# Moving the shift2 modulation rows from the start of the kernel into the late two-slot row stream, with new accumulator places, PSUM columns and waits

A Trainium2 kernel in raw Bass, reviewed for correctness before it was run.

## The reference

~~~python
import jax, jax.numpy as jnp
from jax import lax
import numpy as np
D_MODEL = 1024
BATCH = 1
SEQ = 512
DEPTH = 1
N_HEADS = 8
HEAD_DIM = 64
ATTN_WIDTH = N_HEADS * HEAD_DIM
IDX_HEADS = 4
IDX_DIM = 64
TOPK_MAX = 256
Q_BLOCK = 128
POOL_WINDOWS = (2, 4, 8, 16)
POOL_GROUPS = 4
POOL_GROUP_DIM = 128
POOL_WIDTH = POOL_GROUPS * POOL_GROUP_DIM
D_FF = 2816
CONV_WIDTH = 3
EPS = 1e-6
N_MOD = 6
IN_SIZES = (ATTN_WIDTH, ATTN_WIDTH, ATTN_WIDTH,
            IDX_HEADS * IDX_DIM, IDX_DIM, IDX_HEADS,
            POOL_WIDTH,
            D_MODEL, D_MODEL)
IN_TOTAL = sum(IN_SIZES)
kernel_name = "hybrid_dsa_pool_convffn_block"
def split_cols(a, sizes):
    outs = []
    off = 0
    for s in sizes:
        outs.append(a[..., off:off + s])
        off += s
    return outs
def rms_norm(x, g):
    xf = x.astype(jnp.float32)
    y = xf * lax.rsqrt(jnp.mean(xf * xf, axis=-1, keepdims=True) + EPS)
    return (y * g.astype(jnp.float32)).astype(x.dtype)
def modulate(x, g, shift, scale):
    return rms_norm(x, g) * (1.0 + scale[:, None, :]) + shift[:, None, :]
def alibi_slopes(n_heads):
    return 2.0 ** (-8.0 * jnp.arange(1, n_heads + 1, dtype=jnp.float32) / n_heads)
def dsa_sparse_attention(q, k, v, qi, ki, wi):
    B, S, H, Dh = q.shape
    topk = min(TOPK_MAX, S // 4)
    nb = S // Q_BLOCK
    slopes = alibi_slopes(H)
    key_pos = jnp.arange(S, dtype=jnp.int32)
    scale = HEAD_DIM ** -0.5
    def to_blocks(a):
        return a.reshape((B, nb, Q_BLOCK) + a.shape[2:]).swapaxes(0, 1)
    def block_fn(args):
        qb, qib, wib, bidx = args
        qpos = bidx * Q_BLOCK + jnp.arange(Q_BLOCK, dtype=jnp.int32)
        ilog = jnp.einsum('bqhd,bsd->bqhs', qib, ki).astype(jnp.float32)
        iscore = jnp.einsum('bqhs,bqh->bqs', jax.nn.relu(ilog), wib.astype(jnp.float32))
        causal = key_pos[None, :] <= qpos[:, None]
        iscore = jnp.where(causal[None], iscore, -jnp.inf)
        _, sel = lax.top_k(iscore, topk)
        kg = jax.vmap(lambda kk, ii: kk[ii])(k, sel)
        vg = jax.vmap(lambda vv, ii: vv[ii])(v, sel)
        s = jnp.einsum('bqhd,bqkhd->bhqk', qb, kg).astype(jnp.float32) * scale
        dist = (qpos[None, :, None] - sel).astype(jnp.float32)
        s = s - slopes[None, :, None, None] * dist[:, None]
        valid = sel <= qpos[None, :, None]
        s = jnp.where(valid[:, None], s, -jnp.inf)
        p = jax.nn.softmax(s, axis=-1).astype(vg.dtype)
        return jnp.einsum('bhqk,bqkhd->bqhd', p, vg)
    out = lax.map(block_fn, (to_blocks(q), to_blocks(qi), to_blocks(wi),
                             jnp.arange(nb, dtype=jnp.int32)))
    return out.swapaxes(0, 1).reshape(B, S, H, Dh)
def multiscale_pool(u, w_grp, pool_scale):
    B, S, P = u.shape
    uf = u.astype(jnp.float32)
    cs = jnp.pad(jnp.cumsum(uf, axis=1), ((0, 0), (1, 0), (0, 0)))
    t = jnp.arange(S, dtype=jnp.float32)
    groups = []
    for g, w in enumerate(POOL_WINDOWS):
        c_g = cs[:, :, g * POOL_GROUP_DIM:(g + 1) * POOL_GROUP_DIM]
        upper = c_g[:, 1:]
        lower = jnp.pad(c_g, ((0, 0), (w - 1, 0), (0, 0)))[:, :S]
        count = jnp.minimum(t + 1.0, float(w))[None, :, None]
        mean = (upper - lower) / count
        groups.append(mean - uf[:, :, g * POOL_GROUP_DIM:(g + 1) * POOL_GROUP_DIM])
    pooled = jnp.stack(groups, axis=2).astype(u.dtype)
    mixed = jnp.einsum('bsgc,gcd->bsgd', pooled, w_grp).reshape(B, S, P)
    return mixed * pool_scale
def conv_ffn(h, w_up, conv_w, conv_b, w_down):
    S = h.shape[1]
    up = h @ w_up
    padded = jnp.pad(up, ((0, 0), (CONV_WIDTH - 1, 0), (0, 0)))
    y = conv_b + sum(conv_w[j] * padded[:, j:j + S] for j in range(CONV_WIDTH))
    a, b = jnp.split(y, 2, axis=-1)
    return (jax.nn.silu(a) * b) @ w_down
def setup_inputs(seed: int = 0) -> dict:
    key = jax.random.key(seed)
    ks = jax.random.split(key, 20)
    f = jnp.float32
    D = D_MODEL
    nrm = lambda k, shape, fan: jax.random.normal(k, shape, f) * (fan ** -0.5)
    return {
        "x": jax.random.normal(ks[0], (BATCH, SEQ, D), f),
        "c": jax.random.normal(ks[1], (BATCH, D), f),
        "w_ada": nrm(ks[2], (DEPTH, D, N_MOD * D), D) * 0.5,
        "b_ada": jax.random.normal(ks[3], (DEPTH, N_MOD * D), f) * 0.02,
        "norm1_g": 1.0 + 0.05 * jax.random.normal(ks[4], (DEPTH, D), f),
        "w_in": nrm(ks[5], (DEPTH, D, IN_TOTAL), D),
        "q_norm_g": 1.0 + 0.05 * jax.random.normal(ks[6], (DEPTH, HEAD_DIM), f),
        "k_norm_g": 1.0 + 0.05 * jax.random.normal(ks[7], (DEPTH, HEAD_DIM), f),
        "w_attn_br": nrm(ks[8], (DEPTH, ATTN_WIDTH, D), ATTN_WIDTH),
        "w_pool_grp": nrm(ks[9], (DEPTH, POOL_GROUPS, POOL_GROUP_DIM, POOL_GROUP_DIM), POOL_GROUP_DIM),
        "pool_scale": 1.0 + 0.1 * jax.random.normal(ks[10], (DEPTH, POOL_WIDTH), f),
        "w_pool_br": nrm(ks[11], (DEPTH, POOL_WIDTH, D), POOL_WIDTH),
        "w_out": nrm(ks[12], (DEPTH, D, D), D),
        "norm2_g": 1.0 + 0.05 * jax.random.normal(ks[13], (DEPTH, D), f),
        "w_up": nrm(ks[14], (DEPTH, D, 2 * D_FF), D),
        "conv_w": nrm(ks[15], (DEPTH, CONV_WIDTH, 2 * D_FF), CONV_WIDTH),
        "conv_b": jax.random.normal(ks[16], (DEPTH, 2 * D_FF), f) * 0.02,
        "w_down": nrm(ks[17], (DEPTH, D_FF, D), D_FF),
    }
def reference(x, c, w_ada, b_ada, norm1_g, w_in, q_norm_g, k_norm_g, w_attn_br,
              w_pool_grp, pool_scale, w_pool_br, w_out, norm2_g, w_up, conv_w,
              conv_b, w_down):
    B, S, D = x.shape
    for l in range(DEPTH):
        mod = jax.nn.silu(c) @ w_ada[l] + b_ada[l]
        shift1, scale1, gate1, shift2, scale2, gate2 = jnp.split(mod, N_MOD, axis=-1)
        h = modulate(x, norm1_g[l], shift1, scale1)
        proj = h @ w_in[l]
        q, k, v, qi, ki, wi, u_pool, g_attn, g_pool = split_cols(proj, IN_SIZES)
        q = rms_norm(q.reshape(B, S, N_HEADS, HEAD_DIM), q_norm_g[l])
        k = rms_norm(k.reshape(B, S, N_HEADS, HEAD_DIM), k_norm_g[l])
        v = v.reshape(B, S, N_HEADS, HEAD_DIM)
        qi = qi.reshape(B, S, IDX_HEADS, IDX_DIM) * (IDX_DIM ** -0.5)
        wi = wi * (IDX_HEADS ** -0.5)
        attn = dsa_sparse_attention(q, k, v, qi, ki, wi).reshape(B, S, ATTN_WIDTH)
        y_attn = attn @ w_attn_br[l]
        y_pool = multiscale_pool(u_pool, w_pool_grp[l], pool_scale[l]) @ w_pool_br[l]
        merged = jax.nn.sigmoid(g_attn) * y_attn + jax.nn.sigmoid(g_pool) * y_pool
        x = x + gate1[:, None, :] * (merged @ w_out[l])
        h2 = modulate(x, norm2_g[l], shift2, scale2)
        x = x + gate2[:, None, :] * conv_ffn(h2, w_up[l], conv_w[l], conv_b[l], w_down[l])
    return x
_drawn_inputs = setup_inputs
def setup_inputs(seed=0):
    import zlib
    import numpy as np
    out = dict(_drawn_inputs(seed))
    spreads = {}
    factors = {'norm1_g': 3.005,
     'q_norm_g': 8.0,
     'k_norm_g': 8.0,
     'pool_scale': 3.569,
     'norm2_g': 3.736,
     'conv_b': 8.0}
    for name, (base, spread) in spreads.items():
        noise = np.random.default_rng([zlib.crc32(name.encode()), seed]).standard_normal(out[name].shape)
        drawn = base * np.exp(spread * noise) if base else spread * noise
        out[name] = __import__('jax').numpy.asarray(drawn.astype(out[name].dtype))
    for name, factor in factors.items():
        out[name] = (out[name] * factor).astype(out[name].dtype)
    return out
~~~

## The kernel before

This version passed the check below.

Parts that the change does not touch are left out, as marked.

~~~python
from contextlib import ExitStack
import concourse.bass as bass
from concourse import mybir
F32 = mybir.dt.float32
F32R = mybir.dt.float32r
ALU = mybir.AluOpType
ACT = mybir.ActivationFunctionType
AX_X = mybir.AxisListType.X
P = 128
S, D, FF = 512, 1024, 2816
H, HD = 8, 64
IH = 4
TOPK = 128
TAPS = 3
EPS = 1e-6
NT = S // P
KD = D // P
KA = H * HD // P
KF = FF // P
WINDOWS = (2, 4, 8, 16)
PAD = 16
WU = KD * P
C_Q, C_K, C_V, C_QI, C_KI = 0, 512, 1024, 1536, 1792
C_U = C_KI + HD + IH
C_GA, C_GP = C_U + 512, C_U + 512 + D
V_ADA, V_NORM1, V_NORM2, V_POOL, V_Q, V_K, V_END = 0, 48, 56, 64, 68, 69, 70
BIG = 1e32
FUTURE = -3.0e38
TAKEN = -3.4e38
TAKEN_BELOW = -3.2e38
NSTAGE = 3
NRING = 3
NBANK = 3
# ... lines 34 to 37 left out
NPAIRS = offset(NT)
STEPS = NT * H
SLOTS = STEPS + 5
ORDER = (0, 3, 1, 2)
FILLERS = tuple((kind, m + n) for kind, m in (("gp", 2), ("pb", 0), ("gp", 4), ("pb", 2), ("gp", 6), ("pb", 4),
                                              ("pb", 6), ("ga", 0), ("ga", 2)) for n in range(2))
MC, WC = 480, NT * 2 * H
ROW_LOADS = 11
ROW_TURN = {3: 0, 2: 1, 4: 2, 5: 3}
COLUMN_TURN = {3: 0, 4: 1}
FIRST = (("qi", 0), ("qi", 1), ("kw", 0), ("q", 0), ("q", 1), ("q", 2), ("q", 3))
FIRST_AT = (512, 640, 768, 0, 128, 256, 384)
FIRST_BANK = (3, 4, 0, 1, 2, 5, 6)
FIRST_COLUMNS = ((C_Q, 512, 0), (C_QI, 384, 512))
KS = 896
KQ = KD // 2
THREE = ((0, 0), (0, 1), (1, 0))
HALVES = (slice(0, S // 2), slice(S // 2, S))
# ... lines 56 to 65 left out
SOURCES = {
# ... lines 67 to 177 left out
def build_layer(nc, x, c, w_ada, b_ada, norm1_g, w_in, q_norm_g, k_norm_g, w_attn_br, w_pool_grp, pool_scale,
# ... lines 179 to 194 left out
    with ExitStack() as ctx:
# ... lines 196 to 240 left out
        rowsum = arena("rowsum", [P, S], F32, 84)
        ada_first = [arena(f"ada_first{q}", [P, KD, S], F32, (16, 32, 62, 89)[q]) for q in range(KQ)]
        qT = arena("qT", [P, 2, KA, S], F32R, 0)
        kT = arena("kT", [P, 2, KA, S], F32R, 16)
# ... lines 245 to 277 left out
        junk2 = arena("junk2", [P, S], F32, 101)
        xs = arena("xs", [P, 2, D], F32, 48)
        full = arena("full", [P, 2, KD, P], F32, 56)
        merged = arena("merged", [P, 2, KD, S], F32R, 16)
        tga = arena("tga", [P, 4, S], F32, 48)
        msum = arena("msum", [P, 2, S], F32, 84)
        ada_row = [arena(f"ada_row{n}", [P, D], F32, 16 + 4 * n) for n in range(KD)]
        macc_rows = arena("macc_rows", [P, D], F32, 50)
        macc_gain = arena("macc_gain", [P, D], F32, 84)
        ada_mid = [arena(f"ada_mid{n}", [P, 2, D], F32, (88, 56)[n]) for n in range(2)]
        ada_last = [arena(f"ada_last{q}", [P, 2, D], F32, (20, 28, 36, 72)[q]) for q in range(KD // 2)]
        guT = arena("guT", [P, 2, KF, S], F32R, 0)
        ya = arena("ya", [P, 2, S], F32, 88)
        yb = arena("yb", [P, 2, S], F32, 92)
        ost = arena("ost", [P, NT, S], F32, 88)
        banks = [ctx.enter_context(nc.psum_tensor(f"bank{n}", [P, S], F32)) for n in range(8)]
        SC, PT, OB = banks[3:5], banks[5:7], banks[7]
        HEADS = (OB, banks[2])
        SUMS = ((OB, OB), SC)
        TURN = ((SC[1], PT[0]), (PT[1], OB))
        def gate_banks(n):
            return PT if n else (OB, banks[sch.bank[sch.chunk["wo", 1, 2]]])
        def accumulator(j):
            return {3: macc_rows, 4: macc_gain}.get(j, macc)
        def column_bank(j):
            return {3: PT[0], 4: OB}[j]
        def sem(name):
            return ctx.enter_context(nc.semaphore(name))
        rows_in = sem("rows_in")
        x_in = [sem(f"x_in{t}") for t in range(NT)]
        wgrp_in = sem("wgrp_in")
        ada_row_in = [sem(f"ada_row_in{n}") for n in range(KD)]
        ada_mid_in = [sem(f"ada_mid_in{n}") for n in range(2)]
        ada_last_in = [sem(f"ada_last_in{q}") for q in range(KD // 2)]
        ada_in = [[sem(f"ada_in{q}_{half}") for half in range(2)] for q in range(KQ)]
        stage_in = [sem(f"stage_in{n}") for n in range(NSTAGE)]
        stored = [sem(f"stored{n}") for n in range(NT)]
        gate_in = sem("gate_in")
# ... lines 316 to 333 left out
        first_ok = sem("first_ok")
        sums_ok = sem("sums_ok")
        mod_sum = sem("mod_sum")
        first_mod = sem("first_mod")
        row_ok = sem("row_ok")
        col_ok = sem("col_ok")
        mod_col = sem("mod_col")
        mod_ok = sem("mod_ok")
        n_ok = sem("n_ok")
        h_hi = sem("h_hi")
# ... lines 344 to 466 left out
        def _(sp):
            def load_item(n):
                item = sch.items[n]
                if n >= NSTAGE:
                    sp.wait_ge(low, sch.last_use[n - NSTAGE][1])
                slot = stage[:, n % NSTAGE, :]
                kind, w, columns, k0, k1, chunks = item
                if kind == "first":
                    for c0, wide, c in FIRST_COLUMNS:
                        sp.dma_start(slot[:, 0:2 * KS].rearrange("p (k n) -> p k n", n=KS)[:, :, c:c + wide],
                                     weights[w][:, k0:k1, c0:c0 + wide]).then_inc(stage_in[n % NSTAGE], 16)
                    return
                if len(columns) == 2:
                    for part, c0 in enumerate(columns):
                        sp.dma_start(slot[:, part * WU:(part + 1) * WU].rearrange("p (k n) -> p k n", n=P),
                                     weights[w][:, k0:k1, c0:c0 + P]).then_inc(stage_in[n % NSTAGE], 16)
                    return
                c0, = columns
                wide = chunks * P
                sp.dma_start(slot[:, 0:(k1 - k0) * wide].rearrange("p (k n) -> p k n", n=wide),
                             weights[w][:, k0:k1, c0:c0 + wide]).then_inc(stage_in[n % NSTAGE], 16)
            def load_first(q):
                for half in range(2):
                    ks = slice(half * KQ, (half + 1) * KQ)
                    for j in range(2):
                        c0 = j * D + 2 * q * P
                        sp.dma_start(ada_first[q][:, ks, 2 * j * P:2 * (j + 1) * P], ada[:, ks, c0:c0 + 2 * P]
                                     ).then_inc(ada_in[q][half], 16)
            def load_last(q):
                sp.dma_start(ada_last[q][:, :, :], ada[:, 2 * q:2 * q + 2, 5 * D:6 * D]
                             ).then_inc(ada_last_in[q], 16)
            for t in range(NT):
                sp.dma_start(xtok[:, t, :], x[0, t * P:(t + 1) * P, :]).then_inc(x_in[t], 16)
            for r, src in ((V_ADA, b_ada), (V_NORM1, norm1_g), (V_NORM2, norm2_g), (V_POOL, pool_scale)):
                v = src[0].rearrange("(k p) -> k p", p=P)
                sp.dma_start(rows[r:r + v.shape[0], 0, :], v).then_inc(rows_in, 16)
            for r, src in ((V_Q, q_norm_g), (V_K, k_norm_g)):
                for half in range(2):
                    sp.dma_start(rows[r:r + 1, 0, half * HD:(half + 1) * HD], src).then_inc(rows_in, 16)
            taps = conv_w[0].rearrange("j (m p) -> (j m) p", p=P)
            sp.dma_start(rows[:, 1, :], taps[0:P, :]).then_inc(rows_in, 16)
            sp.dma_start(rows[0:TAPS * 2 * KF - P, 2, :], taps[P:TAPS * 2 * KF, :]).then_inc(rows_in, 16)
            sp.dma_start(rows[TAPS * 2 * KF - P:(TAPS + 1) * 2 * KF - P, 2, :],
                          conv_b[0].rearrange("(m p) -> m p", p=P)).then_inc(rows_in, 16)
            def load_row(k):
                if k % 4 == 0:
                    sp.wait_ge(sums_ok, k // 4 + 1)
                sp.dma_start(ada_row[k][:, :], ada[:, k, 3 * D:4 * D]).then_inc(ada_row_in[k], 16)
            for n, item in enumerate(sch.items):
                if n < KQ:
                    load_first(n)
                if n == KQ + 4:
                    sp.wait_ge(sums_ok, KQ - 1)
                    sp.dma_start(wgrp[:, :, :], w_pool_grp[0].rearrange("g c d -> c g d")).then_inc(wgrp_in, 16)
                if item[:3] == ("w", "up", (3 * P, FF + 3 * P)):
                    sp.wait_ge(x2_ok, 2 * NT)
                    sp.dma_start(gate_row[:, :], b_ada[0:1, 5 * D:6 * D].to_broadcast([P, D])).then_inc(gate_in, 16)
                    for q in range(KD // 2):
                        load_last(q)
                load_item(n)
                if n == KQ - 1:
                    for k in range(KD):
                        load_row(k)
            for n in range(2 * NT):
                half, t = divmod(n, NT)
                sp.wait_ge(out_ok, n + 1)
                sp.dma_start(out[0, t * P:(t + 1) * P, half * S:(half + 1) * S], ost[:, t, :]).then_inc(stored[t], 16)
            for t in range(NT):
                sp.wait_ge(stored[t], 32)
        @block.gpsimd
        def _(pool):
            pool.memset(ident[:, :], 0.0).then_inc(consts, 1)
            pool.memset(cap[:, :], -TAKEN_BELOW).then_inc(consts, 1)
            pool.memset(halves[:, :], 0.0).then_inc(consts, 1)
            pool.memset(ones[:, :], 1.0).then_inc(consts, 1)
            pool.memset(eps[:, :], EPS).then_inc(consts, 1)
            pool.memset(cpad[:, :, :], 0.0).then_inc(consts, 1)
            pool.iota(dist[:, :], [[-1, S]], base=(NT - 1) * P, channel_multiplier=1,
                      allow_small_or_imprecise_dtypes=True).then_inc(consts, 1)
            pool.iota(invn[:, :], [[1, PAD]], base=1, channel_multiplier=0,
                      allow_small_or_imprecise_dtypes=True).then_inc(consts, 1)
            pool.wait_ge(consts, 8)
            pool.affine_select(out=ident[:, :], in_=ident[:, :], compare_op=ALU.not_equal, fill=1.0, base=0,
                               pattern=[[-1, P]], channel_multiplier=1).then_inc(consts, 1)
            pool.affine_select(out=cap[:, :], in_=cap[:, :], compare_op=ALU.is_ge, fill=FUTURE, base=0,
                               pattern=[[-1, P]], channel_multiplier=1).then_inc(consts, 1)
            pool.affine_select(out=halves[:, 0:1], in_=halves[:, 0:1], compare_op=ALU.is_ge, fill=1.0, base=-HD,
                               pattern=[[0, 1]], channel_multiplier=1).then_inc(consts, 1)
            pool.affine_select(out=halves[:, 1:2], in_=halves[:, 1:2], compare_op=ALU.is_gt, fill=1.0, base=HD,
                               pattern=[[0, 1]], channel_multiplier=-1).then_inc(consts, 1)
            pool.affine_select(out=dsel[:, 0:P], in_=dist[:, (NT - 1) * P:S], compare_op=ALU.is_ge, fill=BIG, base=0,
                               pattern=[[-1, P]], channel_multiplier=1).then_inc(consts, 1)
            summed = [KD]
            pool.wait_ge(low, KD)
            def low_parts(upto):
                while summed[0] < upto:
                    n = summed[0]
                    pool.wait_ge(high, n + 1)
                    if unit_before(n) is not None:
                        pool.wait_ge(used, unit_before(n) + 1)
                    pool.tensor_tensor(unit_split(n, 1), unit_source(n), unit_split(n, 0).bitcast(F32),
                                       ALU.subtract).then_inc(low, 1)
                    summed[0] += 1
            adds = [0]
            def window_sums(g):
                pool.wait_ge(drained["act"], drained_count[sch.chunk["u", g]][1])
                if g == 1:
                    pool.wait_ge(mod_sum, KD)
                if g >= 2:
                    pool.wait_ge(p_ok, g - 1)
                if g < 2:
                    pool.memset(u[g][:, 0:PAD], 0.0).then_inc(pad_ok, 1)
                    pool.wait_ge(pad_ok, g + 1)
                src, have = u[g % 2], 1
                while have < WINDOWS[g]:
                    if have > 1:
                        pool.wait_ge(w_step, adds[0])
                    dst = wsum[g % 2][0] if src is not wsum[g % 2][0] else wsum[g % 2][1]
                    last = 2 * have == WINDOWS[g]
                    ins = pool.tensor_tensor(dst[:, 2 * have - 1:], src[:, 2 * have - 1:],
                                             src[:, have - 1:PAD + S - have], ALU.add)
                    if last:
                        ins.then_inc(w_ok, 1)
                    else:
                        ins.then_inc(w_step, 1)
                        adds[0] += 1
                    src, have = dst, 2 * have
            def pooled_low(g):
                pool.wait_ge(p_hi, g + 1)
                pool.tensor_tensor(pooled[g % 2][:, 1, :], pmean[g % 2][:, :], pooled[g % 2][:, 0, :].bitcast(F32),
                                   ALU.subtract).then_inc(p_lo, 1)
            def k_low(m):
                pool.wait_ge(k_hi, m + 1)
                pool.tensor_tensor(kT[:, 1, m, :], kraw[:, m, :], kT[:, 0, m, :].bitcast(F32),
                                   ALU.subtract).then_inc(k_lo, 1)
            def through(name):
# ... lines 603 to 626 left out
        def _(act):
# ... lines 628 to 660 left out
            for q in range(KQ):
                act.wait_ge(sums_ok, q + 1)
                me.did(act.activation(rowsum[:, :], OB[:, :], ACT.Copy), row_ok)
                high_parts(2 * q + 1)
# ... lines 665 to 702 left out
            def v_kept(m):
                act.wait_ge(v_t, m + 1)
                me.did(act.activation(vS[:, :, 2 * m:2 * m + 2, :],
                                      PT[m % 2][:, :].rearrange("p (t h d) -> p t h d", t=NT, h=2), ACT.Copy), v_ok)
            def v_raw(m):
                chunk(("v", m))
# ... lines 709 to 716 left out
            def k_spread(m):
                src = stat[:, 2, :].rearrange("p (t h) -> p t h", h=2 * H)[:, :, H + 2 * m:H + 2 * m + 2]
                if m == 0:
                    act.wait_ge(qk_inv, 1)
                me.did(act.activation(kroot[:, m, :].rearrange("p (t h d) -> p t h d", t=NT, h=2),
                                      src.unsqueeze(3).to_broadcast([P, NT, 2, HD]), ACT.Copy), kroot_ok)
            def k_high(m):
                act.wait_ge(kn_ok, m + 1)
# ... lines 725 to 736 left out
                chunk(("k", m))
                squared(1, m, ("k", m))
                me.did(act.activation(kraw[:, m, :], bank(("k", m))[:, :], ACT.Copy), drained["act"])
            def pool_gate(m):
                chunk(("gp", m))
                me.did(act.activation(ypool[:, m, :], bank(("gp", m))[:, :], ACT.Tanh, scale=0.5), drained["act"])
            act.wait_ge(mod_sum, KD)
            query(0)
            query(1)
            relus(2)
            high_parts(KD + 2)
            relus(6)
            high_parts(KD + 3)
# ... lines 750 to 807 left out
            for t in range(SLOTS):
# ... lines 809 to 824 left out
                if 3 <= t < STEPS + 3:
                    n = (step_of(t - 3)[1] + 1) * P
                    act.wait_ge(prob_t, t - 2)
                    if t >= 6:
                        act.wait_ge(pv_ok, t - 5)
                    me.did(act.activation(pT[:, (t - 3) % 3, 0:n], PT[(t - 3) % 2][:, 0:n], ACT.Copy), pt_ok)
                if t and filler(t - 1)[1] == "low":
                    kind, m = filler(t - 1)[0]
# ... lines 833 to 838 left out
            def load_mid(n):
                if n == 0:
                    act.wait_ge(exp_ok, STEPS)
                if n == 1:
                    act.wait_ge(used, sch.unit["pb", KD - 1] + 1)
                if n >= 2:
                    act.wait_ge(mod_sum, KD * ROW_TURN[2] + 2 * (n - 1))
                j, q = (2, 4)[n // 4], n % 4
                act.dma_start(ada_mid[n % 2][:, :, :], ada[:, 2 * q:2 * q + 2, j * D:(j + 1) * D]
                              ).then_inc(ada_mid_in[n % 2], 16)
            def merged_high(m):
                act.wait_ge(m_ok, m + 1)
                me.did(act.activation(merged[:, 0, m, :], msum[:, m % 2, :], ACT.Copy, scale=0.5), m_hi)
            load_mid(0)
            act.dma_start(gate_row[:, :], b_ada[0:1, 2 * D:3 * D].to_broadcast([P, D])).then_inc(gate_in, 16)
            load_mid(1)
            for m in range(0, KD, 2):
                if m == 2:
                    load_mid(2)
                    load_mid(3)
                for n in (m, m + 1):
                    chunk(("ab", n))
                    merged_high(n)
                if m + 4 < KD:
                    gate(m + 4)
                    gate(m + 5)
            load_mid(4)
            load_mid(5)
            high_parts(sch.unit["out", 1, NT - 1] + 1)
            load_mid(6)
            load_mid(7)
            def square_half(half, t):
                act.wait_ge(x2_ok, half * NT + t + 1)
                if half or t:
                    act.wait_ge(x2_sq, half * NT + t)
                me.did(act.activation(junk2[:, :], xtok[:, t, half * S:(half + 1) * S], ACT.Square,
                                      accum_out=tstat[:, half, t:t + 1]), x2_sq)
            def token_root(t):
                act.wait_ge(x2_sum, t + 1)
                me.did(act.activation(tstat[:, 2, t:t + 1], tstat[:, 1, t:t + 1], ACT.Sqrt, bias=eps[:, 0:1],
                                      scale=1.0 / D), x2_root)
            def scaled(t):
                act.wait_ge(x2_inv, t + 1)
                if t >= 2:
                    act.wait_ge(xs_t, 2 * (t - 1))
                for half in range(2):
                    cols = slice(half * S, (half + 1) * S)
                    me.did(act.activation(xs[:, t % 2, cols], xtok[:, t, cols], ACT.Copy, scale=tstat[:, 3, t:t + 1]),
                           xs_ok)
            def h2_high(t, half):
# ... lines 889 to 935 left out
        def _(dve):
# ... lines 937 to 942 left out
                me.did(copy_of(conv[:, 0:P], banks[0][:, P:2 * P]))
                me.did(copy_of(conv[:, P:(TAPS + 1) * 2 * KF], banks[0][:, 2 * P:(TAPS + 1) * 2 * KF + P]))
                me.settle()
                me.did(dve.tensor_scalar(qgain[:, :], vec[:, V_Q:V_Q + 1], HD ** -0.5, None, ALU.mult), vecs)
            def mod_row_of(j, k):
                q, r = divmod(k, 2)
                if j == 3:
                    dve.wait_ge(ada_row_in[k], 16)
                    row = ada_row[k][:, :]
                elif j in (2, 4):
                    n = q + (0, 4)[j // 4]
                    if r == 0:
                        dve.wait_ge(ada_mid_in[n % 2], 16 * (n // 2 + 1))
                    row = ada_mid[n % 2][:, r, :]
                else:
                    if r == 0:
                        dve.wait_ge(ada_last_in[q], 16)
                    row = ada_last[q][:, r, :]
                acc = accumulator(j)
                if k == 0:
                    if j == 2:
                        dve.wait_ge(used, sch.unit["mg", KA - 2] + 1)
                    if j == 4:
                        dve.wait_ge(m_lo, KD)
                    if j == 5:
                        dve.wait_ge(gate_sum, 2)
                    me.did(dve.tensor_scalar(acc[:, :], row, csil[:, 0:1], None, ALU.mult), mod_sum)
                else:
                    dve.wait_ge(mod_sum, KD * ROW_TURN[j] + k)
                    me.did(dve.scalar_tensor_tensor(out=acc[:, :], in0=row, scalar=csil[:, k:k + 1],
                                                    in1=acc[:, :], op0=ALU.mult, op1=ALU.add), mod_sum)
            def mod_rows(j, q):
                mod_row_of(j, 2 * q)
                mod_row_of(j, 2 * q + 1)
            def mod_vector(j):
                dve.wait_ge(mod_col, COLUMN_TURN[j] + 1)
                src = column_bank(j)[:, MC:MC + KD]
                me.did(dve.tensor_tensor(mod[:, j * KD:(j + 1) * KD], src,
                                         vec[:, V_ADA + j * KD:V_ADA + (j + 1) * KD], ALU.add), mod_ok)
                if j == 4:
                    me.settle()
                    me.did(dve.scalar_tensor_tensor(out=gs[:, 1, :], in0=mod[:, j * KD:(j + 1) * KD], scalar=1.0,
                                                    in1=vec[:, V_NORM2:V_NORM2 + KD], op0=ALU.add, op1=ALU.mult),
                           gain_ok)
            def gate_vector(n):
                dve.wait_ge(gate_in, 16 * (n + 1))
                dve.wait_ge(gate_sum, 2 * (n + 1))
# ... lines 990 to 1003 left out
            def first_vectors(q):
                ks, rows_at = slice(2 * q, 2 * q + 2), slice(KD + 2 * q, KD + 2 * q + 2)
                dve.wait_ge(col_ok, q + 1)
                me.did(dve.tensor_tensor(mod[:, ks], OB[:, MC:MC + 2], vec[:, V_ADA + 2 * q:V_ADA + 2 * q + 2],
                                         ALU.add))
                me.did(dve.tensor_tensor(mod[:, rows_at], OB[:, MC + 2:MC + 4],
                                         vec[:, V_ADA + KD + 2 * q:V_ADA + KD + 2 * q + 2], ALU.add), first_mod)
                me.settle()
# ... lines 1012 to 1032 left out
            for q in range(KQ):
# ... lines 1034 to 1038 left out
                        dve.wait_ge(h_lo, k - 1)
                    me.did(dve.tensor_scalar(full1[:, k % 2, :], xT[:, k, :], gs[:, 0, k:k + 1], mod[:, k:k + 1],
                                             ALU.mult, ALU.add), n_ok)
                for k in (2 * q, 2 * q + 1):
                    first_low(k)
                    low_parts(k + 1)
                for k in ((), (), (0, 1, 2, 3, 4), (5, 6, 7))[q]:
                    mod_row_of(3, k)
            def low_of(out_ap, full, hi, signal):
                me.did(dve.tensor_tensor(out_ap, full, hi.bitcast(F32), ALU.subtract), signal)
            for m in range(2):
                dve.wait_ge(part_hi, m + 1)
                low_of(qiT[:, 1, m, :], bank(("qi", m))[:, :], qiT[:, 0, m, :], drained["dve"])
            dve.wait_ge(part_hi, 4)
# ... lines 1053 to 1061 left out
            dve.wait_ge(wi_t, 1)
            me.did(dve.tensor_scalar(wi[:, :], OB[:, WC:WC + NT * IH], IH ** -0.5, None, ALU.mult), wi_ok)
            def row_of(tensor, i):
                return tensor[:, offset(i) - P:offset(i + 1) - P]
# ... lines 1066 to 1081 left out
            def top_rounds(n):
                for _ in range(n):
                    src = work if rounds[0] else iscore
                    me.settle()
                    found = [me.did(dve.max(top8[:, i, :], row_of(src, i))) for i in range(1, NT)]
                    for i in range(1, NT):
                        me.settle(found[i - 1])
                        me.did(dve.match_replace(out=row_of(work, i), in_to_replace=top8[:, i, :],
                                                 in_values=row_of(src, i), imm_value=TAKEN))
                    rounds[0] += 1
            index_sum(0)
# ... lines 1093 to 1106 left out
            def pool_mean(g):
                window = WINDOWS[g]
                src, own, mean = wsum[g % 2][g % 2], u[g % 2], pmean[g % 2]
                dve.wait_ge(w_ok, g + 1)
                if g >= 2:
                    dve.wait_ge(p_lo, g - 1)
                me.did(dve.scalar_tensor_tensor(out=mean[:, window - 1:], in0=src[:, PAD + window - 1:],
                                                scalar=1.0 / window, in1=own[:, PAD + window - 1:],
                                                op0=ALU.mult, op1=ALU.subtract))
                me.did(dve.tensor_tensor(mean[:, 0:window - 1], src[:, PAD:PAD + window - 1], invn[:, 0:window - 1],
                                         ALU.mult))
                me.settle()
                me.did(dve.tensor_tensor(mean[:, 0:window - 1], mean[:, 0:window - 1], own[:, PAD:PAD + window - 1],
                                         ALU.subtract), p_ok)
            def k_normed(m):
                dve.wait_ge(kroot_t, m + 1)
                me.did(dve.scalar_tensor_tensor(out=kraw[:, m, :], in0=kraw[:, m, :], scalar=vec[:, V_K:V_K + 1],
                                                in1=(SC + PT)[m][:, :], op0=ALU.mult, op1=ALU.mult), kn_ok)
            top_rounds(8)
            pool_mean(0)
            top_rounds(2)
            pool_mean(1)
            mod_vector(3)
            top_rounds(2)
            pool_mean(2)
            top_rounds(1)
            mixed(0)
            pool_mean(3)
            top_rounds(2)
# ... lines 1136 to 1199 left out
            for m in range(KD):
                if m:
                    merged_low(m - 1)
                if m in (2, 4):
                    mod_rows(2, m - 2)
                    mod_rows(2, m - 1)
                await_chunk(dve, ("ab", m))
                dve.wait_ge(drained["act"], drained_count[sch.chunk["ga", m]][1])
                if m >= 2:
                    dve.wait_ge(m_lo, m - 1)
                me.did(dve.scalar_tensor_tensor(out=msum[:, m % 2, :], in0=tga[:, m % 4, :], scalar=1.0,
                                                in1=bank(("ab", m))[:, :], op0=ALU.add, op1=ALU.mult), drained["dve"])
                me.settle()
                me.did(dve.tensor_tensor(msum[:, m % 2, :], msum[:, m % 2, :], ypool[:, m, :], ALU.add), m_ok)
            merged_low(KD - 1)
            for q in range(KD // 2):
                mod_rows(4, q)
            gate_vector(0)
            me.settle()
            def residual(n, half, t, done, waits, into, signal):
                cols = slice(half * S, (half + 1) * S)
                dve.wait_ge(done, waits)
                me.did(dve.tensor_tensor(into[0], banks[sch.bank[sch.chunk[n, half, t]]][:, :], gate_row[:, cols],
                                         ALU.mult), drained["dve"])
# ... lines 1224 to 1253 left out
            wo_residual(1, 0)
            token_sum(0)
            token_inverse(0)
            for t in (1, 2):
                wo_residual(1, t)
                if t == 1:
                    mod_vector(4)
                    me.settle()
                h2_full(t - 1, 0)
                token_sum(t)
                h2_full(t - 1, 1)
                token_inverse(t)
                h2_low(t - 1)
# ... lines 1267 to 1286 left out
            for m in range(KF):
# ... lines 1288 to 1294 left out
                if 4 <= m < 4 + KD:
                    mod_row_of(5, m - 4)
                if m == 4 + KD:
                    gate_vector(1)
            gu_low(KF - 1)
            for half in range(2):
# ... lines 1301 to 1309 left out
        def _(pe):
# ... lines 1311 to 1348 left out
            def first_sums(q):
# ... lines 1350 to 1354 left out
                for half in range(2):
                    pe.wait_ge(ada_in[q][half], 32)
                    for g in range(KQ):
                        k = half * KQ + g
                        mm = pe.matmul(OB[32 * g:32 * (g + 1), :], cpad[:, k, :], ada_first[q][:, k, :],
                                       start=half == 0, stop=half == 1)
                mm.then_inc(sums_ok, 1)
            def first_columns(q):
                pe.wait_ge(row_ok, q + 1)
                for n in range(4):
                    mm = pe.matmul(OB[:, MC + n:MC + n + 1], rowsum[:, n * P:(n + 1) * P], ones[:, 0:1],
                                   start=True, stop=True)
                mm.then_inc(col_ok, 1)
# ... lines 1368 to 1395 left out
                first_products(KD - 1, h_hi, 0, 0, (name,))
                first_products(KD - 1, h_lo, 1, 0, (name,))
                first_products(KD - 1, h_hi, 0, 1, (name,), stop=True).then_inc(used if name == FIRST[-1] else first_ok, 1)
            def mod_columns(j):
                pe.wait_ge(mod_sum, KD * (ROW_TURN[j] + 1))
                for k in range(KD):
                    mm = pe.matmul(column_bank(j)[:, MC + k:MC + k + 1], accumulator(j)[:, k * P:(k + 1) * P],
                                   ones[:, 0:1],
                                   start=True, stop=True)
                mm.then_inc(mod_col, 1)
            def gate_sums(j, n):
                pe.wait_ge(mod_sum, KD * (ROW_TURN[j] + 1))
                for half in range(2):
                    pe.matmul(gate_banks(n)[half][:, :], ones[:, :], macc[:, half * S:(half + 1) * S],
                              start=True, stop=True).then_inc(gate_sum, 1)
            def wi_turn():
                pe.wait_ge(wi_row, 1)
                for t in range(NT):
                    mm = pe.transpose(OB[:, WC + t * IH:WC + (t + 1) * IH], wiT[0:IH, t * P:(t + 1) * P],
                                      ident[0:IH, 0:IH])
                mm.then_inc(wi_t, 1)
# ... lines 1417 to 1444 left out
            def v_turn(m):
                pe.wait_ge(drained["act"], drained_count[sch.chunk["v", m]][1])
                if m >= 2:
                    pe.wait_ge(v_ok, m - 1)
                else:
                    await_drained(pe, ("q", 2 + m))
                for t in range(NT):
                    mm = pe.transpose(PT[m % 2][:, t * P:(t + 1) * P], vraw[:, m % 2, t * P:(t + 1) * P], ident[:, :])
                mm.then_inc(v_t, 1)
            def k_turn(m):
                pe.wait_ge(kroot_ok, m + 1)
                if m >= 2:
                    pe.wait_ge(v_ok, m + 1)
                    pe.wait_ge(mod_ok, 1)
                for t in range(NT):
                    mm = pe.transpose((SC + PT)[m][:, t * P:(t + 1) * P], kroot[:, m, t * P:(t + 1) * P], ident[:, :])
                mm.then_inc(kroot_t, 1)
            def group(g):
                pe.wait_ge(p_lo, g + 1)
                product(("mg", g), pooled[g % 2][:, :, :].rearrange("p a (k n) -> p a k n", k=1))
# ... lines 1465 to 1494 left out
            product(("v", 3), hT)
            v_turn(2)
            product(("u", 0), hT)
            v_turn(3)
            for g in range(1, KA):
                product(("u", g), hT)
                if g == 1:
                    pe.wait_ge(v_ok, NT - 1)
                    mod_columns(3)
            product(("k", 0), hT)
            for m in range(1, KA):
                group(m - 1)
                product(("k", m), hT)
            await_bank(pe, ("gp", 0))
            high_products(sch.unit["gp", 0], bank(("gp", 0)), hT, blocks=halves_of[0])
# ... lines 1510 to 1584 left out
            def x2_turn(t):
# ... lines 1586 to 1588 left out
                if t == 1:
                    await_drained(pe, ("wo", 0, NT - 1))
                    pe.wait_ge(gate_ok, 2)
                    pe.wait_ge(mod_ok, 2)
                if t >= 2:
                    pe.wait_ge(full_ok, 2 * (t - 1))
# ... lines 1595 to 1600 left out
            for pair in range(NT):
                pe.wait_ge(m_lo, 2 * pair + 2)
                for t in range(NT):
# ... lines 1604 to 1608 left out
                    if t == NT - 1:
                        mm.then_inc(used, 1)
                    elif pair == NT - 1:
                        mm.then_inc(wo_done, 1)
                if pair == NT - 2:
                    await_bank(pe, ("wo", 1, 2))
                    gate_sums(2, 0)
            for t in range(NT):
                name = ("wo", 1, t)
                await_tile_bank(name)
                for pair in range(NT):
                    mm = tile_products(sch.unit["out", 1, pair], bank(name), merged, t, 2 * pair, pair == 0,
                                       pair == NT - 1)
                    if t == NT - 1:
                        mm.then_inc(used, 1)
                    elif pair == NT - 1:
                        mm.then_inc(wo_done, 1)
                    if t == NT - 1 and pair == 0:
                        x2_turn(1)
                if t == 0:
                    pe.wait_ge(gate_ok, 2)
                    mod_columns(4)
                if t == 1:
                    x2_turn(0)
            firsts = (("ua", 0), ("ub", 0), ("ua", 1), ("ub", 1))
            for half in range(2):
                pe.wait_ge(h2_lo, NT * (half + 1))
                for n, name in enumerate(firsts):
                    if half == 0:
# ... lines 1638 to 1647 left out
            for half in range(2):
                for pair in range(KF // 2):
                    pe.wait_ge(gu_lo, 2 * pair + 2)
                    for t in range(NT):
# ... lines 1652 to 1656 left out
                        if t == NT - 1:
                            mm.then_inc(used, 1)
                        elif pair == KF // 2 - 1:
                            mm.then_inc(dn_done, 1)
_INS = ['x', 'c', 'w_ada', 'b_ada', 'norm1_g', 'w_in', 'q_norm_g', 'k_norm_g', 'w_attn_br', 'w_pool_grp', 'pool_scale',
        'w_pool_br', 'w_out', 'norm2_g', 'w_up', 'conv_w', 'conv_b', 'w_down']
_OUTS = [((1, 512, 1024), 'float32')]
def kernel(**inputs):
# ... lines 1665 to 1670 left out
    for name in _INS:
        a = _np.ascontiguousarray(inputs[name])
        arrays[f"in_{name}_dram"] = a
        args.append(nc.dram_tensor(f"in_{name}_dram", a.shape, _mybir.dt.from_np(a.dtype), kind="ExternalInput").ap())
    for i, (shape, dtype) in enumerate(_OUTS):
        dt = _mybir.dt.from_np(_np.dtype(dtype))
        args.append(nc.dram_tensor(f"out_{i}_dram", shape, dt, kind="ExternalOutput").ap())
# ... lines 1678 to 1682 left out
~~~

## The change

The rows of `w_ada` for the second shift (j = 3) no longer get their own eight early buffers and semaphores. They go through the `ada_mid` ring between gate1 (j = 2) and scale2 (j = 4), so twelve loads serve three row groups in order. This takes 4 KiB-per-partition row loads and eight vector accumulations out of the opening, together with the waits that guarded them. Both column sums now land side by side in `OB` during the second half of the output projection, and they are added to the bias just before the second norm uses them.

~~~diff
--- before.py
+++ after.py
@@ -42,9 +42,9 @@
 FILLERS = tuple((kind, m + n) for kind, m in (("gp", 2), ("pb", 0), ("gp", 4), ("pb", 2), ("gp", 6), ("pb", 4),
                                               ("pb", 6), ("ga", 0), ("ga", 2)) for n in range(2))
 MC, WC = 480, NT * 2 * H
 ROW_LOADS = 11
-ROW_TURN = {3: 0, 2: 1, 4: 2, 5: 3}
+ROW_TURN = {2: 0, 3: 1, 4: 2, 5: 3}
 COLUMN_TURN = {3: 0, 4: 1}
 FIRST = (("qi", 0), ("qi", 1), ("kw", 0), ("q", 0), ("q", 1), ("q", 2), ("q", 3))
 FIRST_AT = (512, 640, 768, 0, 128, 256, 384)
 FIRST_BANK = (3, 4, 0, 1, 2, 5, 6)
@@ -280,11 +280,10 @@
         full = arena("full", [P, 2, KD, P], F32, 56)
         merged = arena("merged", [P, 2, KD, S], F32R, 16)
         tga = arena("tga", [P, 4, S], F32, 48)
         msum = arena("msum", [P, 2, S], F32, 84)
-        ada_row = [arena(f"ada_row{n}", [P, D], F32, 16 + 4 * n) for n in range(KD)]
-        macc_rows = arena("macc_rows", [P, D], F32, 50)
-        macc_gain = arena("macc_gain", [P, D], F32, 84)
+        macc_rows = arena("macc_rows", [P, D], F32, 84)
+        macc_gain = arena("macc_gain", [P, D], F32, 52)
         ada_mid = [arena(f"ada_mid{n}", [P, 2, D], F32, (88, 56)[n]) for n in range(2)]
         ada_last = [arena(f"ada_last{q}", [P, 2, D], F32, (20, 28, 36, 72)[q]) for q in range(KD // 2)]
         guT = arena("guT", [P, 2, KF, S], F32R, 0)
         ya = arena("ya", [P, 2, S], F32, 88)
@@ -299,15 +298,14 @@
             return PT if n else (OB, banks[sch.bank[sch.chunk["wo", 1, 2]]])
         def accumulator(j):
             return {3: macc_rows, 4: macc_gain}.get(j, macc)
         def column_bank(j):
-            return {3: PT[0], 4: OB}[j]
+            return OB
         def sem(name):
             return ctx.enter_context(nc.semaphore(name))
         rows_in = sem("rows_in")
         x_in = [sem(f"x_in{t}") for t in range(NT)]
         wgrp_in = sem("wgrp_in")
-        ada_row_in = [sem(f"ada_row_in{n}") for n in range(KD)]
         ada_mid_in = [sem(f"ada_mid_in{n}") for n in range(2)]
         ada_last_in = [sem(f"ada_last_in{q}") for q in range(KD // 2)]
         ada_in = [[sem(f"ada_in{q}_{half}") for half in range(2)] for q in range(KQ)]
         stage_in = [sem(f"stage_in{n}") for n in range(NSTAGE)]
@@ -507,12 +505,8 @@
             sp.dma_start(rows[:, 1, :], taps[0:P, :]).then_inc(rows_in, 16)
             sp.dma_start(rows[0:TAPS * 2 * KF - P, 2, :], taps[P:TAPS * 2 * KF, :]).then_inc(rows_in, 16)
             sp.dma_start(rows[TAPS * 2 * KF - P:(TAPS + 1) * 2 * KF - P, 2, :],
                           conv_b[0].rearrange("(m p) -> m p", p=P)).then_inc(rows_in, 16)
-            def load_row(k):
-                if k % 4 == 0:
-                    sp.wait_ge(sums_ok, k // 4 + 1)
-                sp.dma_start(ada_row[k][:, :], ada[:, k, 3 * D:4 * D]).then_inc(ada_row_in[k], 16)
             for n, item in enumerate(sch.items):
                 if n < KQ:
                     load_first(n)
                 if n == KQ + 4:
@@ -523,11 +517,8 @@
                     sp.dma_start(gate_row[:, :], b_ada[0:1, 5 * D:6 * D].to_broadcast([P, D])).then_inc(gate_in, 16)
                     for q in range(KD // 2):
                         load_last(q)
                 load_item(n)
-                if n == KQ - 1:
-                    for k in range(KD):
-                        load_row(k)
             for n in range(2 * NT):
                 half, t = divmod(n, NT)
                 sp.wait_ge(out_ok, n + 1)
                 sp.dma_start(out[0, t * P:(t + 1) * P, half * S:(half + 1) * S], ost[:, t, :]).then_inc(stored[t], 16)
@@ -569,10 +560,8 @@
                     summed[0] += 1
             adds = [0]
             def window_sums(g):
                 pool.wait_ge(drained["act"], drained_count[sch.chunk["u", g]][1])
-                if g == 1:
-                    pool.wait_ge(mod_sum, KD)
                 if g >= 2:
                     pool.wait_ge(p_ok, g - 1)
                 if g < 2:
                     pool.memset(u[g][:, 0:PAD], 0.0).then_inc(pad_ok, 1)
@@ -739,9 +728,8 @@
                 me.did(act.activation(kraw[:, m, :], bank(("k", m))[:, :], ACT.Copy), drained["act"])
             def pool_gate(m):
                 chunk(("gp", m))
                 me.did(act.activation(ypool[:, m, :], bank(("gp", m))[:, :], ACT.Tanh, scale=0.5), drained["act"])
-            act.wait_ge(mod_sum, KD)
             query(0)
             query(1)
             relus(2)
             high_parts(KD + 2)
@@ -842,9 +830,9 @@
                 if n == 1:
                     act.wait_ge(used, sch.unit["pb", KD - 1] + 1)
                 if n >= 2:
                     act.wait_ge(mod_sum, KD * ROW_TURN[2] + 2 * (n - 1))
-                j, q = (2, 4)[n // 4], n % 4
+                j, q = 2 + n // 4, n % 4
                 act.dma_start(ada_mid[n % 2][:, :, :], ada[:, 2 * q:2 * q + 2, j * D:(j + 1) * D]
                               ).then_inc(ada_mid_in[n % 2], 16)
             def merged_high(m):
                 act.wait_ge(m_ok, m + 1)
@@ -864,10 +852,10 @@
                     gate(m + 5)
             load_mid(4)
             load_mid(5)
             high_parts(sch.unit["out", 1, NT - 1] + 1)
-            load_mid(6)
-            load_mid(7)
+            for n in range(6, 12):
+                load_mid(n)
             def square_half(half, t):
                 act.wait_ge(x2_ok, half * NT + t + 1)
                 if half or t:
                     act.wait_ge(x2_sq, half * NT + t)
@@ -878,8 +866,10 @@
                 me.did(act.activation(tstat[:, 2, t:t + 1], tstat[:, 1, t:t + 1], ACT.Sqrt, bias=eps[:, 0:1],
                                       scale=1.0 / D), x2_root)
             def scaled(t):
                 act.wait_ge(x2_inv, t + 1)
+                if t == 1:
+                    act.wait_ge(mod_col, 2)
                 if t >= 2:
                     act.wait_ge(xs_t, 2 * (t - 1))
                 for half in range(2):
                     cols = slice(half * S, (half + 1) * S)
@@ -945,13 +935,10 @@
                 me.settle()
                 me.did(dve.tensor_scalar(qgain[:, :], vec[:, V_Q:V_Q + 1], HD ** -0.5, None, ALU.mult), vecs)
             def mod_row_of(j, k):
                 q, r = divmod(k, 2)
-                if j == 3:
-                    dve.wait_ge(ada_row_in[k], 16)
-                    row = ada_row[k][:, :]
-                elif j in (2, 4):
-                    n = q + (0, 4)[j // 4]
+                if j in (2, 3, 4):
+                    n = q + 4 * (j - 2)
                     if r == 0:
                         dve.wait_ge(ada_mid_in[n % 2], 16 * (n // 2 + 1))
                     row = ada_mid[n % 2][:, r, :]
                 else:
@@ -961,9 +948,9 @@
                 acc = accumulator(j)
                 if k == 0:
                     if j == 2:
                         dve.wait_ge(used, sch.unit["mg", KA - 2] + 1)
-                    if j == 4:
+                    if j == 3:
                         dve.wait_ge(m_lo, KD)
                     if j == 5:
                         dve.wait_ge(gate_sum, 2)
                     me.did(dve.tensor_scalar(acc[:, :], row, csil[:, 0:1], None, ALU.mult), mod_sum)
@@ -975,9 +962,9 @@
                 mod_row_of(j, 2 * q)
                 mod_row_of(j, 2 * q + 1)
             def mod_vector(j):
                 dve.wait_ge(mod_col, COLUMN_TURN[j] + 1)
-                src = column_bank(j)[:, MC:MC + KD]
+                src = column_bank(j)[:, (j - 3) * KD:(j - 2) * KD]
                 me.did(dve.tensor_tensor(mod[:, j * KD:(j + 1) * KD], src,
                                          vec[:, V_ADA + j * KD:V_ADA + (j + 1) * KD], ALU.add), mod_ok)
                 if j == 4:
                     me.settle()
@@ -1041,10 +1028,8 @@
                                              ALU.mult, ALU.add), n_ok)
                 for k in (2 * q, 2 * q + 1):
                     first_low(k)
                     low_parts(k + 1)
-                for k in ((), (), (0, 1, 2, 3, 4), (5, 6, 7))[q]:
-                    mod_row_of(3, k)
             def low_of(out_ap, full, hi, signal):
                 me.did(dve.tensor_tensor(out_ap, full, hi.bitcast(F32), ALU.subtract), signal)
             for m in range(2):
                 dve.wait_ge(part_hi, m + 1)
@@ -1125,9 +1110,8 @@
             top_rounds(8)
             pool_mean(0)
             top_rounds(2)
             pool_mean(1)
-            mod_vector(3)
             top_rounds(2)
             pool_mean(2)
             top_rounds(1)
             mixed(0)
@@ -1212,10 +1196,12 @@
                 me.settle()
                 me.did(dve.tensor_tensor(msum[:, m % 2, :], msum[:, m % 2, :], ypool[:, m, :], ALU.add), m_ok)
             merged_low(KD - 1)
             for q in range(KD // 2):
+                mod_rows(3, q)
+            gate_vector(0)
+            for q in range(KD // 2):
                 mod_rows(4, q)
-            gate_vector(0)
             me.settle()
             def residual(n, half, t, done, waits, into, signal):
                 cols = slice(half * S, (half + 1) * S)
                 dve.wait_ge(done, waits)
@@ -1256,8 +1242,9 @@
             token_inverse(0)
             for t in (1, 2):
                 wo_residual(1, t)
                 if t == 1:
+                    mod_vector(3)
                     mod_vector(4)
                     me.settle()
                 h2_full(t - 1, 0)
                 token_sum(t)
@@ -1398,9 +1385,9 @@
                 first_products(KD - 1, h_hi, 0, 1, (name,), stop=True).then_inc(used if name == FIRST[-1] else first_ok, 1)
             def mod_columns(j):
                 pe.wait_ge(mod_sum, KD * (ROW_TURN[j] + 1))
                 for k in range(KD):
-                    mm = pe.matmul(column_bank(j)[:, MC + k:MC + k + 1], accumulator(j)[:, k * P:(k + 1) * P],
+                    mm = pe.matmul(column_bank(j)[:, (j - 3) * KD + k:(j - 3) * KD + k + 1], accumulator(j)[:, k * P:(k + 1) * P],
                                    ones[:, 0:1],
                                    start=True, stop=True)
                 mm.then_inc(mod_col, 1)
             def gate_sums(j, n):
@@ -1454,9 +1441,8 @@
             def k_turn(m):
                 pe.wait_ge(kroot_ok, m + 1)
                 if m >= 2:
                     pe.wait_ge(v_ok, m + 1)
-                    pe.wait_ge(mod_ok, 1)
                 for t in range(NT):
                     mm = pe.transpose((SC + PT)[m][:, t * P:(t + 1) * P], kroot[:, m, t * P:(t + 1) * P], ident[:, :])
                 mm.then_inc(kroot_t, 1)
             def group(g):
@@ -1497,11 +1483,8 @@
             product(("u", 0), hT)
             v_turn(3)
             for g in range(1, KA):
                 product(("u", g), hT)
-                if g == 1:
-                    pe.wait_ge(v_ok, NT - 1)
-                    mod_columns(3)
             product(("k", 0), hT)
             for m in range(1, KA):
                 group(m - 1)
                 product(("k", m), hT)
@@ -1626,10 +1609,11 @@
                     if t == NT - 1 and pair == 0:
                         x2_turn(1)
                 if t == 0:
                     pe.wait_ge(gate_ok, 2)
+                    mod_columns(3)
+                if t == 1:
                     mod_columns(4)
-                if t == 1:
                     x2_turn(0)
             firsts = (("ua", 0), ("ub", 0), ("ua", 1), ("ub", 1))
             for half in range(2):
                 pe.wait_ge(h2_lo, NT * (half + 1))
~~~

## The check

The check is the build for the chip, then a run in the instruction-level simulator with its race detector on. The run must end, and the outputs must be finite and agree with the reference within bounds. The ways it can end:

A. it passes
B. a data race: two accesses to the same memory (SBUF, PSUM or DRAM) that nothing orders, a PSUM bank conflict among them
C. a semaphore race: a wait that different increments can meet, or an increment or clear that is not ordered with a wait and can change what the wait sees
D. deadlock or hang: instructions wait on each other for ever, whether the build finds the cycle, the simulator stops, or the run times out
E. NaN or inf turns up in an output or on the way
F. wrong values: finite, but they differ from the reference by more than the check allows
G. a read of memory that was never written or still holds another tile's data, or an access out of bounds
H. the build refuses the kernel: no space, an operand or instruction that the hardware rules do not allow, or a check of the builder such as low-precision accumulation
I. the chip stops the program with an error

## The review, before the run

**Row ring.** `load_mid(n)` for n ≥ 2 waits `mod_sum >= 2*(n - 1)`, because `ROW_TURN[2]` is now 0. Load n-2 feeds rows 2(n-2) and 2(n-2)+1, so `mod_sum` reaches exactly 2(n-1) once that slot is consumed. The DVE uses `n = q + 4*(j - 2)`, giving 0..11, and waits `16 * (n // 2 + 1)`. Only one load per slot semaphore is in flight. This is safe.

**`mod_sum` totals.** DVE order is j = 2, 3, 4, 5, matching turns 0..3. The PE waits 8 for `gate_sums(2, 0)`, 16 and 24 for the columns, and 32 for gate2. The early waits for `KD` on ACT and Pool are removed; left in, they would hang.

**Deadlock.** ACT now sits in loads 6..11. Load 11 needs `mod_sum >= 20`, hence `gate_vector(0)`, hence `gate_sum` 2. The PE issues that after pair NT-2 of the first half, which needs nothing from ACT behind those loads. `scaled(1)` waits `mod_col` 2, and `mod_columns(4)` precedes `x2_turn(0)` and does not need `scaled(1)`. No cycle found.

**SBUF places.** `macc_rows` (84–88) covers `msum`, and j = 3, k = 0 waits `m_lo >= KD`. The old `macc_gain` held that place over the same span. `macc_gain` (52–56) covers `tga` slots 2 and 3, which are finished by the same wait, and `xs[:, 1]`, guarded by `if t == 1: act.wait_ge(mod_col, 2)`. `ada_mid[1]` overlaps `full`, which the DVE writes only after its last row. With `ada_row` gone, kT's area is guarded by ACT's four `sums_ok` waits. Hidden arenas at 52–56 remain a small risk.

**Removed PT[0] use.** `k_turn` drops `mod_ok` 1 correctly, since no columns go to PT[0] any more. `x2_turn(1)` still waits `mod_ok` 2, now given by both vectors late.

**Values.** `(j - 3) * KD + k` gives columns 0..7 and 8..15 on both the write and the read side. `start=True` clears bits, not the data of the other columns. `mod` for j = 3 is ready before `h2_full(0, 0)`, followed by a settle.

**PSUM bank OB: least trust.** Both sums now share one bank. `mod_columns(3)` runs at t == 0 behind `gate_ok` 2. `mod_columns(4)` runs at t == 1, and its only wait is `mod_sum >= 24`.

On the DVE, `mod_vector(3)` comes after `wo_residual(1, 1)` and waits only `mod_col >= 1`. It then reads `OB[:, 0:8]`.

The signal that releases `wo_residual(1, 1)` is attached to the last product of tile t = 1, issued before `mod_columns(4)`. Nothing therefore makes `mod_vector(3)` wait for `mod_columns(4)`: the wait for 2 belongs to `mod_vector(4)`, one call later. In the other direction, the PE does not wait `mod_ok` 1 before writing `OB[:, 8:16]`.

The result is a PE write and a VectorE read of one bank, on all partitions, with no order between them. The bytes are disjoint, so values survive in a plain memory model. The Trainium skill's PSUM page, however, says a collision is per bank and quadrant, whatever columns are touched. The old code had one column group in OB, fenced by `gate_ok` 2 before and `mod_ok` 2 after, so this pair is new. Having the DVE wait `mod_col` 2 before `mod_vector(3)` would close it.

The remaining doubt is whether the detector treats disjoint columns of one bank as a conflict, and whether it judges by ordering or by overlap in time.

Chances: A 0.27, B 0.60, C 0.02, D 0.05, E 0.01, F 0.02, G 0.01, H 0.01, I 0.01.
Forecast: B

## The result

The version failed with a data race.

~~~text
PsumBankConflict: PSUM bank conflict (core 0): DVE READ(bank7) and the earlier PE WRITE(bank7) both use PSUM bank 7, partitions 0-31, and nothing orders them: the earlier instruction is PE instruction #1634 and engine DVE is only synchronized with PE instructions through #1626. Two engines may not access one 2048-byte PSUM bank within the same 32-partition quadrant at the same time, reads included and whether or not their bytes overlap (here partitions 0-127 on PE and 0-127 on DVE): the bank is one single-ported RAM per partition and the hardware does not arbitrate. On trn2 the NEFF runs to completion and NRT reports TRAINIUM_NC_ERROR_TYPE_PSUM_COLLISION (NRT_EXEC_COMPLETED_WITH_ERR, code 1004), a colliding read can return corrupted data and a colliding Activation or DVE write is mostly dropped; measured for every pairing of a PE write, an Activation read or write and a DVE read or write in one block, clean across quadrants and across banks. Order the two with a semaphore wait, or put them on different banks. (neuron-cc's scheduler fences such pairs, in a pass concourse does not run; Tile serializes the accesses to each PSUM bank.)
Prior Instruction I-5501 :  PE Matmult out=[dt.float32@bank7_set+15:[[512, 128], [1, 1]]] in=[dt.float32@ones_53_set:[[128, 128], [1, 1]], dt.float32@macc_gain_140_set+896:[[1024, 128], [1, 128]]] start_tensor_calc=True stop_tensor_calc=True tile_size=(128, 128) tile_position=(0, 0)  update:S[mod_col]++1
Current Instruction I-2977 : DVE TensorTensor wait:S[mod_col]>=1 out=[dt.float32@mod_59_set+24:[[48, 128], [1, 8]]] in=[dt.float32@bank7_set:[[512, 128], [1, 8]], dt.float32@vec_55_set+24:[[70, 128], [1, 8]]] op=AluOpType.add  update:S[mod_ok]++1
~~~

## The repair

A later version passed the same check. Against the failing version:

~~~diff
--- before.py
+++ after.py
@@ -38,19 +38,18 @@
 NPAIRS = offset(NT)
 STEPS = NT * H
 SLOTS = STEPS + 5
 ORDER = (0, 3, 1, 2)
 FILLERS = tuple((kind, m + n) for kind, m in (("gp", 2), ("pb", 0), ("gp", 4), ("pb", 2), ("gp", 6), ("pb", 4),
                                               ("pb", 6), ("ga", 0), ("ga", 2)) for n in range(2))
 MC, WC = 480, NT * 2 * H
 ROW_LOADS = 11
 ROW_TURN = {2: 0, 3: 1, 4: 2, 5: 3}
-COLUMN_TURN = {3: 0, 4: 1}
 FIRST = (("qi", 0), ("qi", 1), ("kw", 0), ("q", 0), ("q", 1), ("q", 2), ("q", 3))
 FIRST_AT = (512, 640, 768, 0, 128, 256, 384)
 FIRST_BANK = (3, 4, 0, 1, 2, 5, 6)
 FIRST_COLUMNS = ((C_Q, 512, 0), (C_QI, 384, 512))
 KS = 896
 KQ = KD // 2
 THREE = ((0, 0), (0, 1), (1, 0))
 HALVES = (slice(0, S // 2), slice(S // 2, S))
 def index_steps(n):
@@ -956,19 +955,19 @@
                     me.did(dve.tensor_scalar(acc[:, :], row, csil[:, 0:1], None, ALU.mult), mod_sum)
                 else:
                     dve.wait_ge(mod_sum, KD * ROW_TURN[j] + k)
                     me.did(dve.scalar_tensor_tensor(out=acc[:, :], in0=row, scalar=csil[:, k:k + 1],
                                                     in1=acc[:, :], op0=ALU.mult, op1=ALU.add), mod_sum)
             def mod_rows(j, q):
                 mod_row_of(j, 2 * q)
                 mod_row_of(j, 2 * q + 1)
             def mod_vector(j):
-                dve.wait_ge(mod_col, COLUMN_TURN[j] + 1)
+                dve.wait_ge(mod_col, 2)
                 src = column_bank(j)[:, (j - 3) * KD:(j - 2) * KD]
                 me.did(dve.tensor_tensor(mod[:, j * KD:(j + 1) * KD], src,
                                          vec[:, V_ADA + j * KD:V_ADA + (j + 1) * KD], ALU.add), mod_ok)
                 if j == 4:
                     me.settle()
                     me.did(dve.scalar_tensor_tensor(out=gs[:, 1, :], in0=mod[:, j * KD:(j + 1) * KD], scalar=1.0,
                                                     in1=vec[:, V_NORM2:V_NORM2 + KD], op0=ALU.add, op1=ALU.mult),
                            gain_ok)
             def gate_vector(n):
~~~

## Which parts matter

Each of these was run through the same check:

- only the part of the repair at lines 965 to 965 (from `dve.wait_ge(mod_col, COLUMN_TURN[j] + 1)`) of the failing version: passed the check

## Why

The fault is a wait one count too low for two sums that now share a PSUM bank. In the failing version `column_bank(j)` returns `OB` for both groups, and `OB` is `banks[7]`. `mod_columns(3)` writes columns 0 to 7 of it and `mod_columns(4)` writes columns 8 to 15, by `(j - 3) * KD + k` with `KD` = 8.

On the PE, both calls stand in the second-half projection loop. `mod_columns(3)` runs at `t == 0`. `mod_columns(4)` runs at `t == 1`, after the products of that tile, and its own wait is only `mod_sum` at 24. It does not wait for the DVE to read the first group.

On the DVE, `mod_vector(3)` follows `wo_residual(1, 1)`. It waits `dve.wait_ge(mod_col, COLUMN_TURN[j] + 1)`, which is `mod_col` at 1 because `COLUMN_TURN[3]` is 0. That count covers only `mod_columns(3)`. On this engine the wait for 2 stands in `mod_vector(4)`, one call later.

The tool's two instructions decode to this pair:

- The PE matmul writes `bank7_set+15`, which is (4 - 3) * 8 + 7. It reads `macc_gain` at +896, which is 7 * 128, and it raises `mod_col`. It is the last matmul of `mod_columns(4)`.
- The DVE instruction carries `wait:S[mod_col]>=1`, reads 8 columns from `bank7_set`, and writes `mod` at +24, which is 3 * 8. It is the add in `mod_vector(3)`.

The message says the DVE is synchronized with the PE only through #1626, while the write is #1634. The difference of 8 equals the number of matmuls in `mod_columns(4)`. This fits the last known PE point being just before that group, as the release of `wo_residual(1, 1)` by the tile's last product would give. The body of `wo_residual` is left out, so that last link is inferred.

The columns are disjoint. The tool objects to the bank and quadrant, and both accesses cover partitions 0-127.

Before the change the conflict could not arise in this form. The j = 3 sums were in `PT[0]`, and of the two groups `OB` held the j = 4 sums alone, which the DVE read after `mod_col` 2.

The repair changes the wait to `dve.wait_ge(mod_col, 2)`. Each call of `mod_columns` adds 1, so 2 means both groups have finished writing before the DVE reads `OB`. The later PE turn that may use `OB`, `x2_turn(1)`, still waits `mod_ok` 2, after both vectors. `mod_columns(4)` waits for nothing from `mod_vector(3)`, so the stronger wait closes no cycle.

This is a real order between the two engines, so it cures the fault and does not merely hide it from the checker. The run with the change at line 965 alone passed, so that line decides. Deleting `COLUMN_TURN` only removes a constant that is then unused.

The runs do not settle whether the two accesses would overlap in time on hardware.

## On a chip

Yes, if the read and the matmuls meet in time. The Trainium skill's PSUM page says a TensorE write and a VectorE access in one bank and quadrant at the same time raise `PSUM_COLLISION` (status 1004) even at disjoint columns, and that colliding reads mostly return wrong data, which here would spoil the second shift. No hardware run is shown, so whether they would overlap is open.

## The review in hindsight

The review was right in letter and in cause. The deciding step was to compare the count the reader waits for with everything the PE can have issued into that bank: "Nothing therefore makes `mod_vector(3)` wait for `mod_columns(4)`: the wait for 2 belongs to `mod_vector(4)`, one call later." It then checked the other direction and found that the PE does not wait `mod_ok` 1 either. It also weighed the pair by bank and quadrant instead of by bytes, which is what makes the disjoint columns matter.

The tool's message shows the same pair, with `wait:S[mod_col]>=1` on the DVE side. The remedy it proposed, having the DVE wait `mod_col` 2 before `mod_vector(3)`, is the repair that passed on its own. Its remaining doubt, whether the detector counts disjoint columns of one bank and whether it judges by ordering or by overlap in time, was about the tool, and the message answers both: "whether or not their bytes overlap" and "nothing orders them".

## What to carry to other kernels

When two results that had separate PSUM banks are packed into one bank, recheck every wait on it: a reader of the first result must also be ordered against another engine's writes of the second in the same 32-partition quadrant, even at other columns. A semaphore count that meant "my data is ready" may no longer mean "the bank is quiet". For each such pair, look for a fence in one direction or the other: the reader waiting for the last writer, or the next writer waiting for the reader.
